# A change to a kernel

A Trainium2 kernel in raw Bass. Each change is traced through the code before it is run; then its result is given, and at the end why.

## The inputs

From the reference program:

~~~python
D_MODEL = 1024
BATCH = 1
SEQ = 256
DEPTH = 2
NORM_EPS = 1e-6
GLA_HEADS = 4
GLA_DV = D_MODEL // 8
GLA_DK = GLA_DV // 2
GLA_LOWRANK = 16
GLA_TAU = 16.0
GLA_CHUNK = 64
NSA_HEADS = 8
NSA_KV_GROUPS = 2
NSA_HEAD_DIM = D_MODEL // 16
CMP_BLOCK = 32
CMP_STRIDE = 16
CMP_HIDDEN = 4 * NSA_HEAD_DIM
SEL_BLOCK = 64
N_SELECT = 8
WINDOW = 512
Q_BLOCK = 128
D_INNER = 2 * D_MODEL
SSM_HEAD_DIM = 64
SSM_HEADS = D_INNER // SSM_HEAD_DIM
SSM_GROUPS = 4
SSM_STATE = 128
CONV_K = 4
SSM_CHUNK = 64
CONV_CH = D_INNER + 2 * SSM_GROUPS * SSM_STATE
FFN_DENSE = ((8 * D_MODEL // 3 + 127) // 128) * 128
N_EXPERTS = 8
TOP_K = 2
FFN_EXPERT = 7 * D_MODEL // 2
N_EVEN = (DEPTH + 1) // 2
N_ODD = DEPTH // 2
HYB_SPLITS = (GLA_HEADS * GLA_DK, GLA_HEADS * GLA_DK, GLA_HEADS * GLA_DV, GLA_LOWRANK, GLA_HEADS * GLA_DV,
              NSA_HEADS * NSA_HEAD_DIM, 6 * NSA_KV_GROUPS * NSA_HEAD_DIM, 3 * NSA_HEADS)
HYB_IN = sum(HYB_SPLITS)
SSM_SPLITS = (D_INNER, CONV_CH, SSM_HEADS)
def setup_inputs(seed=0):
    out = dict(first_inputs(seed))
    for name, value in second_inputs(seed + 1).items():
        if name != "x":
            out[name + "_2"] = value
    return out
def setup_inputs(seed=0):
    import zlib
    import numpy as np
    out = dict(_drawn_inputs(seed))
    spreads = {}
    factors = {'gla_gk_bias': 5.545,
     'nsa_cmp_pe': 5.256,
     'dense_mod_b': 2.887,
     'ssm_conv_b': 4.995,
     'ssm_d': 3.194,
     'moe_mod_b': 2.681,
     'gdn_norm_g_2': 8.0,
     'ffn_conv_b_2': 8.0}
    for name, (base, spread) in spreads.items():
        noise = np.random.default_rng([zlib.crc32(name.encode()), seed]).standard_normal(out[name].shape)
        drawn = base * np.exp(spread * noise) if base else spread * noise
        out[name] = __import__('jax').numpy.asarray(drawn.astype(out[name].dtype))
    for name, factor in factors.items():
        out[name] = (out[name] * factor).astype(out[name].dtype)
    return out
~~~

## The kernel

This version passes the check below. Parts that the changes do not touch are left out, as marked.

~~~python
import numpy as np
import concourse.bass as bass
from concourse import mybir
from concourse.alu_op_type import AluOpType as ALU
from contextlib import ExitStack, contextmanager
F32 = mybir.dt.float32
R32 = mybir.dt.float32r
AF = mybir.ActivationFunctionType
AX = mybir.AxisListType
D = 1024
T = 256
KC = 8
# ... lines 13 to 74 left out
    def up(self, event=None):
        self.n += self.by
        if event is not None:
            self.book.value[self.name, event] = self.n
        return self.sem, self.by
    def mark(self, event):
        self.book.value[self.name, event] = self.n
    def at(self, event):
        if self.book.counting:
            return self.sem, self.book.value.get((self.name, event), 1)
        return self.sem, self.book.value[self.name, event]
# ... lines 86 to 88 left out
    def then_inc(self, *sem):
        return self
DONE = Done()
NOTHING = (None, 0)
# ... lines 93 to 95 left out
    def wait_ge(self, sem, n):
        if n > self.passed.get(sem, 0):
            self.passed[sem] = n
            if self.e:
                self.e.wait_ge(sem, n)
    def matmul(self, o, lhsT, rhs, start=True, stop=True, skip=False):
        return self.e.matmul(o, lhsT, rhs, start=start, stop=stop, skip_group_check=skip) if self.e else DONE
# ... lines 103 to 111 left out
    def tensor_scalar(self, o, a, s1, op0, s2=None, op1=None):
        if not self.e:
            return DONE
        return self.e.tensor_scalar(o, a, s1, None, op0) if op1 is None else self.e.tensor_scalar(o, a, s1, s2, op0, op1)
    def scalar_tensor_tensor(self, o, a, s, b, op0, op1):
        return self.e.scalar_tensor_tensor(o, a, s, b, op0, op1) if self.e else DONE
    def tensor_copy(self, o, i):
        return self.e.tensor_copy(o, i) if self.e else DONE
# ... lines 120 to 131 left out
    def dma_start(self, o, i):
        return self.e.dma_start(o, i) if self.e else DONE
# ... lines 134 to 151 left out
    def __init__(self, i, t, was, signal=None, landed=NOTHING):
        self.i, self.t, self.was, self.landing, self.landed = i, t, was, signal, landed
class Ring:
# ... lines 155 to 160 left out
    def take(self, key, i=None):
        if i is None:
            i, self.next = self.next, (self.next + 1) % len(self.tensors)
        was = self.book.left.get((self.name, self.now[i]), NOTHING)
        assert self.book.counting or self.now[i] is None or was is not NOTHING, (self.now[i], key)
        self.now[i] = key
        self.book.place[self.name, key] = i
        return Place(i, self.tensors[i], was, self.landings[i] if self.landings else None)
    def of(self, key):
        i = self.book.place.get((self.name, key), 0) if self.book.counting else self.book.place[self.name, key]
        landed = self.landings[i].at(key) if self.landings else NOTHING
        return Place(i, self.tensors[i], NOTHING, None, landed)
    def leave(self, key, signal):
        self.book.left[self.name, key] = signal.now()
# ... lines 175 to 180 left out
    def take(self, key):
        i = self.numbers[self.k % len(self.numbers)]
        self.k += 1
        return self.ring.take(key, i)
# ... lines 185 to 203 left out
    def __init__(self, key, of, ks, cs, last, home=None, apart=0):
        self.apart = apart
        self.key, self.of, self.ks, self.cs, self.last, self.home = key, of, ks, cs, last, home
# ... lines 207 to 212 left out
def column_units(key, width, step, start=0, end=None):
    end = end or width
    return [Unit(key, (KC, width), slice(0, KC), slice(x, min(end, x + step)), min(end, x + step) == width) for x in range(start, end, step)]
def row_units(key, width, c0, per, last=True):
# ... lines 217 to 229 left out
class Units:
    def __init__(self, S, name, units, size, stack=None, slots=None, buffers=None, depth=NUNIT):
# ... lines 232 to 234 left out
        self.S, self.name, self.units = S, name, list(units)
# ... lines 236 to 254 left out
    def split_hi(self, e, n):
        u, S = self.units[n], self.S
        s = self.place(u)
        e.wait_ge(*s.landed)
# ... lines 259 to 262 left out
        return self.S.g if n in self.on_gpsimd else self.S.v
    def split_lo(self, e, n):
        u, S = self.units[n], self.S
# ... lines 266 to 275 left out
    def columns(self, e, n, hT, hTl, o, c0=0, w=128):
# ... lines 277 to 283 left out
    def rows(self, e, n, hT, hTl, o, h):
# ... lines 285 to 292 left out
class Stepper:
    def __init__(self, gen):
        self.gen, self.pace, self.calls, self.count, self.done = gen(self), (1, 1), 0, 0, set()
# ... lines 296 to 298 left out
    def step(self):
        self.calls += 1
        if self.calls % self.pace[1] < self.pace[0]:
            self.next()
    def until(self, *what):
        while not self.done.issuperset(what):
            self.step()
# ... lines 306 to 312 stand in the diff
        self.nc, self.io, self.cn, self.out = nc, io, cn, out
# ... lines 314 to 317 left out
        psum = [self.ctx.enter_context(nc.psum_tensor(f"ps{i}", [128, 512], F32)) for i in range(8)]
        self.psum = self.ring("psum", psum)
        self.banks = self.pool(range(8))
        slots = self.sb("slots", [128, NSLOT, SLOT])
        self.slot = [slots[:, i, :] for i in range(NSLOT)]
        self.slots = self.ring("slots", self.slot, "weights")
        self.K = {}
        self.X = self.sb("X", [128, 2, D])
        self.xn = self.sb("xn", [128, 2, D])
# ... lines 327 to 334 left out
    def put(self, at, name, shape, dt=F32):
# ... lines 336 to 361 left out
    def load(self, e, key, src, of, pieces=None, slots=None):
# ... lines 363 to 368 left out
    def columns(self, e, key, w, c0, n, slots=None):
        self.load(e, key, w[:, c0:c0 + n].rearrange("(k p) n -> p k n", p=128), (KC, n), slots=slots)
    def rows(self, e, key, w, r0, n, slots=None):
        self.load(e, key, w[r0:r0 + n * 128, :].rearrange("(f p) n -> p f n", p=128), (n, D), slots=slots)
def norm_scalar(c, e, S, ready):
    e.wait_ge(*c.first.g.at("eps"))
    e.table()
    for h in range(2):
# ... lines 377 to 379 left out
        e.activation(c.rst[:, h:h + 1], c.ssq[:, h:h + 1], AF.Ln, scale=1.0 / D, bias=c.eps[:, :]).then_inc(*S.a.up())
        e.wait_ge(*S.a.now())
        e.activation(c.rst[:, h:h + 1], c.rst[:, h:h + 1], AF.Exp, scale=-0.5).then_inc(*S.a.up(("rst", h)))
def norm_vector(c, e, S, h):
    e.wait_ge(*S.a.at(("rst", h)))
    e.tensor_scalar(c.xn[:, h, :], c.X[:, h, :], c.rst[:, h:h + 1], ALU.mult).then_inc(*S.v.up(("xn", h)))
def turn_tensor(c, e, S, src, ready):
    e.wait_ge(*c.ident_landed.at("ident"))
    for n in range(4):
        h, k0 = n // 2, n % 2 * 4
        ps = c.banks.take((S.name, "turned", n))
# ... lines 391 to 400 left out
def modulated_vector(c, e, S, name, hT, hTl, h):
    s1, s2 = c.s12[name]
    side = c.first if name == "hyb" else c.side
    e.wait_ge(*side.v.at(("mod", name, "cols")))
# ... lines 405 to 407 left out
        ps = c.psum.of((S.name, "turned", n))
# ... lines 409 to 416 left out
def modulated_scalar(c, e, S, name, hT, h):
    s1, s2 = c.s12[name]
    side = c.first if name == "hyb" else c.side
    e.wait_ge(*side.v.at(("mod", name, "cols")))
# ... lines 421 to 427 left out
        ps = c.psum.of((S.name, "turned", n))
# ... lines 429 to 437 left out
        ps = c.psum.of((S.name, "turned", n))
# ... lines 439 to 444 left out
        ps = c.psum.of((S.name, "turned", n))
# ... lines 446 to 448 left out
def project_tensor(c, e, S, U, hi, lo, first, tiles, ready, banks=None, begin=None, after=None):
# ... lines 450 to 494 left out
def project_quarters(c, e, S, U, hi, lo, first, tiles, ready, banks=None, begin=None, after=None, hold=2):
# ... lines 496 to 539 left out
def gated_vector(c, e, S, U, name, then):
    g = c.gates[GATE_SLOT[name]]
    c.side_v.until((name, "rows"))
    e.wait_ge(*c.side.v.at(("gate", name)))
# ... lines 544 to 556 left out
def first(c):
    io, K, X, xn = c.io, c.K, c.X, c.xn
    S = c.first = Stage(c, "first")
    for n in ("causal", "tie", "iota", "before", "ident"):
        c.const(n)
    ones = c.ones = c.sb("ones", [128, 128])
# ... lines 563 to 577 left out
    cols, count = {}, {}
    for block, ps in parts.items():
        count[block] = sum(s.shape[0] for _, s in ps)
        cols[block] = c.sb("v_" + block, [128, count[block]])
        at = 0
# ... lines 583 to 586 left out
    sc, sc_e = c.sb("sc", [128, KC]), c.sb("sc_e", [128, KC])
    c.ssq, c.rst, c.eps = c.sb("ssq", [128, 2]), c.sb("rst", [128, 2]), c.sb("eps", [128, 1])
    gates = c.gates = [c.put(4 * i, f"gate{i}", [128, D]) for i in range(3)]
# ... lines 590 to 592 left out
    macc = c.put(12.5, "macc", [128, D])
    beside = c.put(16.5, "beside", [128, 2, D])
    p3 = c.put(66.5, "p3", [128, 4, D])
    rows = {b: beside[:, 0, i * 128:(i + 1) * 128] for i, b in enumerate(now)}
# ... lines 597 to 602 left out
    side = c.side = Stage(c, "side")
    beside_landed = [c.event_signal(f"beside{i}_landed", 16) for i in range(3)]
# ... lines 605 to 618 left out
    def rows_of(e, b):
        at = 0
        for _, s in parts[b]:
            e.dma_start(rows[b][at:at + s.shape[0], :], s).then_inc(*rows_landed[b].up("rows"))
            at += s.shape[0]
    def scalar(e):
        rows_of(e, "c")
        e.table()
        e.wait_ge(*S.v.at(("cols", "c")))
# ... lines 628 to 630 left out
    def turn(e, b, pool):
        ps = pool.take(("cols", b))
# ... lines 633 to 635 left out
        e.wait_ge(*rows_landed[b].at("rows"))
        e.transpose(ps.t[:, 0:n], rows[b][0:n, :], K["ident"]).then_inc(*S.t.up(("cols", b)))
    def turned(e, b):
        ps = c.psum.of(("cols", b))
        e.wait_ge(*S.t.at(("cols", b)))
        e.tensor_copy(cols[b][:, :], ps.t[:, 0:count[b]]).then_inc(*S.v.up(("cols", b)))
        c.psum.leave(("cols", b), S.v)
    def column_sums(e, sig, acc, ready, name, part, pool, ready4=NOTHING):
        ps = pool.take(("mod", name, part))
        e.wait_ge(*ps.was)
        e.wait_ge(*S.g.at("ones"))
        e.wait_ge(*ready)
        for i in range(8):
            if i == 4:
# ... lines 650 to 655 stand in the diff
        e.wait_ge(*tsig.at(("mod", name, part)))
        e.wait_ge(*S.v.at(("cols", "m")))
        s_ = s1 if part else s2
        e.tensor_tensor(s_[:, :], ps.t[:, 0:8], vec[name + "_mod_b"][:, part * 8:part * 8 + 8], ALU.add).then_inc(*vsig.up(("mod", name, part)))
        c.psum.leave(("mod", name, part), vsig)
        if part:
            e.wait_ge(*vsig.now())
            e.scalar_tensor_tensor(s1[:, :], s1[:, :], 1.0, vec[name + "_norm"], ALU.add, ALU.mult).then_inc(*vsig.up(("mod", name, "cols")))
    def tensor(e):
        for b in now:
            turn(e, b, c.banks)
        column_sums(e, S.t, accs[0], S.v.at(("acc", 0)), "hyb", 0, c.banks)
        turn_tensor(c, e, c.hyb, xn, [c.hyb.v.at(("xn", h)) for h in range(2)])
        column_sums(e, S.t, accs[1], S.v.at(("acc", 1, 0)), "hyb", 1, c.banks, S.v.at(("acc", 1)))
    def vector(e):
# ... lines 671 to 676 left out
        e.tensor_tensor(sc[:, :], sc_e[:, :], vec["c"], ALU.mult).then_inc(*S.v.up("sc"))
        e.wait_ge(*S.v.now())
        for part in range(2):
            held = NOTHING
            for k in range(8):
# ... lines 682 to 690 left out
                else:
                    piece = ("hyb_mod", 2 * part + k // 4)
                    s = c.slots.of(piece)
                    e.wait_ge(*s.landed)
# ... lines 695 to 697 left out
                if k == 0:
                    e.tensor_scalar(acc, x, sc[:, 0:1], ALU.mult).then_inc(*S.v.up(("acc", part)))
                elif part and k == 7:
                    for i in range(2):
                        cs = slice(i * 512, (i + 1) * 512)
                        e.scalar_tensor_tensor(acc[:, cs], x[:, cs], sc[:, k:k + 1], acc[:, cs], ALU.mult, ALU.add).then_inc(*S.v.up(("acc", 1) if i else ("acc", 1, 0)))
                else:
                    e.scalar_tensor_tensor(acc, x, sc[:, k:k + 1], acc, ALU.mult, ALU.add).then_inc(*S.v.up(("acc", part)))
# ... lines 706 to 709 left out
        column_done(e, S.t, S.v, "hyb", 1)
    def gpsimd(e):
        e.memset(ones[:, :], 1.0).then_inc(*S.g.up("ones"))
        e.memset(c.eps[:, :], EPS).then_inc(*S.g.up("eps"))
# ... lines 714 to 730 stand in the diff
            yield
            for n, (part, k) in enumerate(chunks):
# ... lines 733 to 739 stand in the diff
                        if name == "hyb":
                            e.wait_ge(*S.t.at(("cols", later[-1])))
                        if name == "dense":
                            e.wait_ge(*S.t.at(("mod", "hyb", 0)))
                        e.dma_start(gates[slot][:, :], io[name + "_mod_b"][0, 2 * D:3 * D].partition_broadcast(128)).then_inc(*bias_landed[name].up("bias"))
                        yield
                    yield
                    yield
# ... lines 748 to 770 stand in the diff
                    last = side.t.at(("mod", name, part))
                    me.done.add((name, ("cols", part)))
                    continue
                for i in range(2):
                    ps = c.psum.of(("gate", name, i))
                    g = gates[slot][:, i * 512:(i + 1) * 512]
                    e.wait_ge(*side.t.at(("gate", name, i)))
                    e.wait_ge(*bias_landed[name].at("bias"))
                    e.tensor_tensor(g, g, ps.t[:, :], ALU.add).then_inc(*side.v.up(("gate", name)))
                    c.psum.leave(("gate", name, i), side.v)
# ... lines 781 to 805 stand in the diff
    c.vectors_vector = lambda e, i: turned(e, later[i])
    c.side_gpsimd, c.side_vector, c.side_tensor = side_gpsimd, side_vector, side_tensor
    S.sync, S.tensor, S.vector, S.scalar, S.gpsimd = sync, tensor, vector, scalar, gpsimd
    return S
def hybrid(c):
    io, K, X, xn, vec, ones = c.io, c.K, c.X, c.xn, c.vec, c.ones
    F = c.first
    S = c.hyb = Stage(c, "hyb")
# ... lines 814 to 818 left out
    mix = c.sb("mix", [128, 2, D], ph)
# ... lines 820 to 912 left out
        ps = bk1.take(("hyb_vb", j))
# ... lines 914 to 919 left out
        ps = c.psum.of(("hyb_vb", j))
# ... lines 921 to 939 left out
        ps = bk1.take(("hyb_tile", n))
# ... lines 941 to 970 left out
        ps = c.psum.of(("hyb_tile", n))
# ... lines 972 to 996 left out
        ps = None if R <= n < QK or V <= n < Q else c.psum.of(("hyb_tile", n))
# ... lines 998 to 1111 left out
    def gla_vector(e, n):
        if n == Z:
            ps = c.psum.of("gla_z")
            e.wait_ge(*F.v.at(("cols", "a")))
# ... lines 1116 to 1185 left out
    def compressed_tensor(e):
        for j in range(2):
# ... lines 1188 to 1191 left out
            e.wait_ge(*s.landed)
            e.wait_ge(*v.at(("xk", j)))
            for i in range(16):
                m = e.matmul(ps.t[0:30, 0:256], xk[:, j, i, :], w[:, i, :], i == 0, i == 15)
            m.then_inc(*t.up(("hx", j)))
# ... lines 1197 to 1204 stand in the diff
            e.wait_ge(*ps.was)
            e.wait_ge(*v.at("gelu"))
# ... lines 1207 to 1210 left out
        ps = bkc.take("nsa_kcT")
# ... lines 1212 to 1219 left out
        ps = bkc.take("nsa_vct")
# ... lines 1221 to 1237 left out
    def compressed_vector(e):
        for j in range(2):
# ... lines 1240 to 1246 left out
            c.side_v.step()
# ... lines 1248 to 1257 left out
        e.wait_ge(*v.now())
# ... lines 1259 to 1266 stand in the diff
            ps = c.psum.of(("nsa_hid", j))
# ... lines 1268 to 1271 left out
        ps = c.psum.of("nsa_kcT")
# ... lines 1273 to 1279 left out
        ps = c.psum.of("nsa_vct")
# ... lines 1281 to 1293 left out
    def blocks_tensor(e, hf):
        qs = slice(hf * 128, hf * 128 + 128)
        for gi in range(2):
# ... lines 1297 to 1299 left out
            e.wait_ge(*v.at("kcT"))
# ... lines 1301 to 1317 stand in the diff
        for _ in range(2):
# ... lines 1319 to 1323 left out
    def blocks_vector(e, hf):
# ... lines 1325 to 1327 left out
        for gi in range(2):
            ps = c.psum.of(("nsa_Sc", hf, gi))
            e.wait_ge(*t.at(("Sc", hf, gi)))
            for j in range(4):
                hd = gi * 4 + j
# ... lines 1333 to 1340 stand in the diff
        e.wait_ge(*v.now())
# ... lines 1342 to 1353 left out
        ps = c.psum.of(("nsa_pc", hf))
# ... lines 1355 to 1366 stand in the diff
        e.wait_ge(*a.at(("qT", 3)))
        e.wait_ge(*a.at(("kb", br)))
        for hf in range(2):
# ... lines 1370 to 1372 left out
            for gi in range(2):
                for j0 in range(0, 4, per):
                    ps = bks.take(("nsa_s", br, hf, gi, j0))
                    e.wait_ge(*ps.was)
# ... lines 1377 to 1382 stand in the diff
                e.wait_ge(*ps.was)
# ... lines 1384 to 1388 left out
                c.side_t.step()
# ... lines 1390 to 1395 left out
            for hd in range(8):
                gi = hd // 4
# ... lines 1398 to 1403 stand in the diff
        for hf in range(2):
# ... lines 1405 to 1422 left out
    def branch_vector(e, br):
# ... lines 1424 to 1426 left out
        for hf in range(2):
            nk = (hf + 1) * 128
            per = 512 // nk
            for gi in range(2):
                for j0 in range(0, 4, per):
# ... lines 1432 to 1437 left out
                        e.scalar_tensor_tensor(S_[:, hd, 0:nk], K["dist"][:, 256 - nk:256], -SLOPE[hd], ps.t[:, (j - j0) * nk:(j - j0 + 1) * nk], ALU.mult, ALU.add).then_inc(*v.up())
# ... lines 1439 to 1444 stand in the diff
            e.wait_ge(*v.now())
            e.wait_ge(*v.at("gt"))
            e.tensor_tensor(fac_[:, :], sm_[:, :], gt[:, hf, :].rearrange("p (a c) -> p c a", c=3)[:, br + 1, :], ALU.mult).then_inc(*v.up(("fac", br, hf)))
            for hd in range(0, 8, 2):
# ... lines 1449 to 1455 left out
                c.side_v.step()
                yield
            ps = c.psum.of(("nsa_o", br, hf))
            e.wait_ge(*v.at(("fac", br, hf)))
# ... lines 1460 to 1465 stand in the diff
            ps = bt.take(("hyb_mT", k))
# ... lines 1467 to 1476 left out
    def mix_vector(e, ks):
        for k in ks:
            ps = c.psum.of(("hyb_mT", k))
            e.wait_ge(*a.at(("mh", k)))
            e.tensor_tensor(ml[:, k, :], ps.t[:, 0:256], mh[:, k, :].bitcast(F32), ALU.subtract).then_inc(*v.up(("ml", k)))
# ... lines 1482 to 1487 stand in the diff
                tile_tensor(e, n - AHEAD)
            if 4 <= n < 11:
# ... lines 1490 to 1496 stand in the diff
        c.side_banks = c.banks
        c.side_t.until(("hyb", "rows"))
        S.t.mark("end")
    def scalar(e):
        norm_scalar(c, e, S, [c.x_landed.at("x")] * 2)
        modulated_scalar(c, e, S, "hyb", hT, 0)
        U.split_hi(e, 0)
        modulated_scalar(c, e, S, "hyb", hT, 1)
# ... lines 1505 to 1515 left out
        for n in range(8 + AHEAD):
# ... lines 1517 to 1520 left out
            if n == AHEAD + 2:
# ... lines 1522 to 1527 stand in the diff
        U.split_lo(e, 0)
        modulated_low(c, e, S, hT, hTl, 1)
        U.split_lo(e, 1)
        for n in range(AHEAD, NU + AHEAD):
# ... lines 1532 to 1534 left out
                c.vectors_vector(e, n - 4)
# ... lines 1536 to 1545 stand in the diff
            o = mix[:, hf, 512:1024]
            e.wait_ge(*g.at(("nb", hf)))
            e.wait_ge(*v.at(("branch", 1, hf)))
            e.tensor_tensor(o, o, nb[0][:, hf, :], ALU.add).then_inc(*v.up(("mix", hf)))
        for n in range(8 + AHEAD):
            if n < 8:
                O.split_lo(e, n)
            if n >= AHEAD:
                if n == AHEAD:
                    mix_vector(e, range(4))
                c.side_v.step()
                if n == AHEAD + 2:
                    mix_vector(e, range(4, 8))
        c.side_v.until(("hyb", "rows"))
# ... lines 1560 to 1563 left out
    S.sync, S.tensor, S.vector, S.scalar, S.gpsimd = sync, tensor, vector, scalar, gpsimd
# ... lines 1565 to 1586 left out
def dense(c):
    io, X, xn = c.io, c.X, c.xn
    before = c.hyb
    S = c.dense = Stage(c, "dense")
# ... lines 1591 to 1608 left out
        c.side_t.pace = (4, 5)
# ... lines 1610 to 1654 left out
    def early_vector(e):
        U.split_lo(e, 0)
# ... lines 1657 to 1666 left out
        c.side_v.pace = (4, 5)
# ... lines 1668 to 1694 left out
    S.early_vector, S.units, S.down = early_vector, U, NU
    S.sync, S.tensor, S.vector, S.scalar, S.gpsimd = sync, tensor, vector, scalar, gpsimd
    return S
def mamba(c):
    io, K, X, xn, vec, ones, gates = c.io, c.K, c.X, c.xn, c.vec, c.ones, c.gates
    before = c.dense
    S = c.mamba = Stage(c, "ssm")
# ... lines 1702 to 1709 left out
    tiles = [("dt", 0)]
# ... lines 1711 to 1766 left out
    landed = c.event_signal("ssm_consts_landed", 16)
# ... lines 1768 to 1777 left out
    def enter(e):
        before.wait_for(e, "end")
        e.wait_ge(*c.side.v.at(("gate", "moe")))
    def gpsimd(e):
        c.follow(e, "side_end")
        enter(e)
        for i, n in enumerate(("ssm_dt_bias", "ssm_a_log")):
            e.dma_start(dcol[:, i:i + 1], io[n][0].rearrange("(p a) -> p a", a=1)).then_inc(*landed.up("consts"))
        e.dma_start(drow[:, :], io["ssm_d"][0].partition_broadcast(128)).then_inc(*landed.up("consts"))
# ... lines 1787 to 1794 left out
        ps = bx.take(("ssm", n))
# ... lines 1796 to 1814 left out
        ps = c.psum.of(("ssm", n))
# ... lines 1816 to 1825 left out
    def tile_vector(e, n):
        c.side_v.step()
        what, r = tiles[n]
        ps = c.psum.of(("ssm", n))
        if what == "dt":
            e.wait_ge(*landed.at("consts"))
# ... lines 1832 to 1841 left out
            e.wait_ge(*c.first.g.at("ones"))
            e.scan(cmT[:, :], ones[0:32, 0:1].to_broadcast([32, T]), daT[:, :]).then_inc(*v.up("cmT"))
# ... lines 1844 to 1853 left out
    def part_tensor(e, what, i):
        if what == "cols":
# ... lines 1856 to 1862 left out
            m.then_inc(*t.up("cols"))
# ... lines 1864 to 1895 left out
        if what == "sum":
# ... lines 1897 to 1900 left out
            e.matmul(ps.t[:, 0:256], ones[:, :], sq[i % 2][:, :], i % 4 == 0, i % 4 == 3).then_inc(*t.up(("st", i)))
    def part_scalar(e, what, i):
# ... lines 1903 to 1907 left out
        if what == "exp":
            E = EB[i % 2][:, :, :].rearrange("p a s -> p (a s)")
            e.table()
            e.wait_ge(*v.at(("rows", i)))
# ... lines 1912 to 1928 left out
    def part_vector(e, what, i):
        if what == "cols":
            ps = c.psum.of("ssm_cols")
            e.wait_ge(*t.at("cols"))
            e.tensor_copy(dtc[:, :, :].rearrange("p a b -> p (a b)"), ps.t[:, 0:64]).then_inc(*v.up())
            e.tensor_copy(cmc[:, :, :].rearrange("p a b -> p (a b)"), ps.t[:, 64:128]).then_inc(*v.up("cols"))
# ... lines 1935 to 1943 left out
        if what == "rows":
            E = EB[i % 2]
            e.wait_ge(*v.at("cols"))
            if i > 1:
                e.wait_ge(*t.at(("y", i - 2)))
            for k, hd in heads(i):
# ... lines 1950 to 1953 left out
                e.tensor_scalar(E[:, k, 256:384], r[:, 128:256], cmc[:, 1, hd:hd + 1], ALU.subtract, 0.0, ALU.min).then_inc(*v.up(("rows", i)))
# ... lines 1955 to 1994 left out
        c.side_t.pace = (1, 1)
# ... lines 1996 to 1999 left out
        project_tensor(c, e, S, U, yh, yl, OUT, [[k] for k in range(16)], lambda k: v.at(("yl", k // 4)), [[0, 1], [2, 3]],
                       None, lambda e, n: parts(part_tensor, e, OUT + n))
# ... lines 2002 to 2019 left out
    def early_vector(e):
        for n in range(EARLY):
            U.split_lo(e, n)
    def vector(e):
        c.side_v.pace = (1, 1)
# ... lines 2025 to 2034 left out
        e.wait_ge(*landed.at("consts"))
# ... lines 2036 to 2046 left out
    S.early_vector, S.units = early_vector, U
    S.sync, S.tensor, S.vector, S.scalar, S.gpsimd = sync, tensor, vector, scalar, gpsimd
    return S
def experts(c):
    io, K, X, xn, ones, gates = c.io, c.K, c.X, c.xn, c.ones, c.gates
    before = c.mamba
# ... lines 2053 to 2092 left out
    def at(n):
        return n // PER, n % PER
# ... lines 2095 to 2115 left out
        if step in (2, 3):
# ... lines 2117 to 2138 left out
        if step in (3, 4):
# ... lines 2140 to 2161 left out
        ps = ubanks.take((S.name, "hT", x, j))
# ... lines 2163 to 2168 left out
        ps = c.psum.of((S.name, "hT", x, j))
# ... lines 2170 to 2176 left out
        ps = c.psum.of((S.name, "hT", x, j))
# ... lines 2178 to 2277 left out
    def summed_vector(e, S, x):
        e.wait_ge(*c.side.v.at(("gate", "moe")))
# ... lines 2280 to 2317 left out
        ps = c.banks.take("moe_logits")
# ... lines 2319 to 2326 left out
        ps = c.banks.take("moe_pos")
# ... lines 2328 to 2342 left out
        ps = c.psum.of("moe_logits")
# ... lines 2344 to 2365 left out
        ps = c.psum.of("moe_pos")
# ... lines 2367 to 2423 left out
    def early_vector(e):
        for n in range(EARLY):
            U.split_lo(e, n)
# ... lines 2427 to 2464 left out
    M.early_vector = early_vector
    return M
def layer(c, l):
    io, K, X, xn, ones, vec = c.io, c.K, c.X, c.xn, c.ones, c.vec
    before = c.again if l == 0 else c.layer0
    S = Stage(c, f"layer{l}")
    if l == 0:
        c.layer0 = S
# ... lines 2473 to 2476 left out
        c.layer1 = S
# ... lines 2478 to 2481 left out
    def at(kb, name, shape, dt=F32):
        return c.put(B + kb, f"{name}{l}", shape, dt)
# ... lines 2484 to 2509 left out
    tiles = [("ab", 0)]
# ... lines 2511 to 2609 left out
    def gpsimd(e):
        if l == 0:
            c.moe.wait_for(e, "end")
# ... lines 2613 to 2627 left out
        for i, n in enumerate(("ln1_g_2", "ln1_b_2")):
            e.dma_start(lnr[:, i, :], io[n][l].partition_broadcast(128)).then_inc(*rows_landed.up("rows"))
# ... lines 2630 to 2632 left out
        for i, n in enumerate(("ln2_g_2", "ln2_b_2")):
            e.dma_start(lnr[:, i, :], io[n][l].partition_broadcast(128)).then_inc(*rows2_landed.up("rows"))
# ... lines 2635 to 2644 left out
    def tile_tensor(e, n):
        what, r = tiles[n]
        if what in ("v", "z"):
            for h in range(2):
                ps = c.psum.of(key(what, h)) if r else bx.take(key(what, h))
                e.wait_ge(*ps.was)
                U.rows(e, n, hT, hTl, ps.t[:, :], h).then_inc(*t.up((what, h)))
# ... lines 2652 to 2689 left out
        ps = c.psum.of(key(what, r))
# ... lines 2691 to 2700 left out
        ps = pool.take(key(what))
# ... lines 2702 to 2705 left out
    def part_tensor(e, what, *i):
        i = i[0] if len(i) == 1 else i
        if what == "cols":
# ... lines 2709 to 2713 left out
            m.then_inc(*t.up("cols"))
# ... lines 2715 to 2893 left out
        ps = c.psum.of(key(what))
# ... lines 2895 to 2897 left out
    def part_vector(e, what, *i):
# ... lines 2899 to 2919 left out
        if what == "cols":
            ps = c.psum.of(key("cols"))
            e.wait_ge(*t.at("cols"))
            e.tensor_copy(col[:, :, :].rearrange("p h c -> p (h c)"), ps.t[:, 0:128]).then_inc(*v.up("cols"))
            c.psum.leave(key("cols"), v)
        if what == "decay":
            ps = c.psum.of(key("decay", i))
            e.wait_ge(*t.at(("decay", i)))
            e.wait_ge(*v.at("cols"))
# ... lines 2929 to 2992 left out
        if what == "px":
            for h in range(2):
                hs = slice(h * 4, h * 4 + 4)
                for name, x, done in (("XP", Xi, "X0"), ("PX", Xt, "Xt")):
# ... lines 2997 to 2999 left out
                    e.wait_ge(*v.at((done, i - 1, h)))
                    e.wait_ge(*t.at((name, i, h)))
                    e.tensor_tensor(flat(x[:, hs, :]), flat(x[:, hs, :]), ps.t[:, :], ALU.subtract).then_inc(*v.up((done, i, h)))
# ... lines 3003 to 3121 left out
    def post_scalar(e, which):
        e.table()
        for h in range(2):
            e.wait_ge(*v.at((which, "mv", h)))
            e.activation(rs_[:, h:h + 1], mv[:, h, 1:2], AF.Ln, bias=ln_eps[:, :]).then_inc(*a.up())
            e.wait_ge(*a.now())
            e.activation(rs_[:, h:h + 1], rs_[:, h:h + 1], AF.Exp, scale=-0.5).then_inc(*a.up((which, "rst", h)))
    def post_vector(e, which, units, landed, h):
# ... lines 3130 to 3138 left out
        e.bn_aggr(mv[:, h, :], st[:, h, :, :].rearrange("p a b -> p (a b)")).then_inc(*v.up((which, "mv", h)))
        e.wait_ge(*v.now())
        e.wait_ge(*landed.at("rows"))
        for i in range(2):
# ... lines 3143 to 3145 left out
            e.wait_ge(*a.at((which, "rst", h)))
            e.scalar_tensor_tensor(X[:, h, cs], xn[:, h, cs], rs_[:, h:h + 1], lnr[:, 1, cs], ALU.mult, ALU.add).then_inc(*v.up((which, h, i)))
# ... lines 3148 to 3160 left out
        turn_tensor(c, e, S, X, [in_ready(h, i) for h in range(2) for i in range(2)])
# ... lines 3162 to 3166 left out
        project_quarters(c, e, S, O, mh, ml, 0, [[k] for k in range(8)], lambda k: v.at(("ml", k)), None,
                       lambda e: mix_tensor(e, range(4)), lambda e, n: mix_tensor(e, range(4, 8) if n == 2 else ()))
# ... lines 3169 to 3190 left out
    def early_scalar(e):
        if l == 0:
            c.moe.wait_for(e, "end")
# ... lines 3194 to 3199 left out
    def early_vector(e):
        if l == 0:
            c.moe.wait_for(e, "end")
            before.wait_for(e, "end")
        e.wait_ge(*g.at("between"))
        for n in range(EARLY):
            U.split_lo(e, n)
# ... lines 3207 to 3213 left out
    def scalar(e):
# ... lines 3215 to 3232 left out
        e.wait_ge(*c.layer0.g.at("ln_eps"))
# ... lines 3234 to 3264 left out
    def vector(e):
# ... lines 3266 to 3314 left out
        if l == 0:
            c.layer1.early_vector(e)
        for h in range(2):
            post_vector(e, "X2", FU, rows2_landed, h)
    S.x_event, S.ffn, S.early_vector, S.early_scalar, S.early_gpsimd = "X2", FU, early_vector, early_scalar, early_gpsimd
    S.sync, S.tensor, S.vector, S.scalar, S.gpsimd = sync, tensor, vector, scalar, gpsimd
    return S
def program(nc, io, cn, out):
    c = Kit(nc, io, cn, out)
    stages = [first(c), hybrid(c), dense(c), mamba(c), experts(c)] + [layer(c, l) for l in range(2)]
    x_out = c.event_signal("out_landed", 16)
    last = stages[-1].result
    def sync(e):
        for s in stages:
            s.sync(e)
        for h in range(2):
            e.wait_ge(*last.v.at((last.x_event, h)))
        e.dma_start(out[0].rearrange("(h p) d -> p h d", p=128), c.X[:, :, :]).then_inc(*x_out.up("out"))
        e.wait_ge(*x_out.at("out"))
    def tensor(e):
        c.side_t = Stepper(lambda me: c.side_tensor(e, me))
        for s in stages:
            s.tensor(e)
    def vector(e):
        c.side_v = Stepper(lambda me: c.side_vector(e, me))
        for s in stages:
# ... lines 3341 to 3349 left out
    for engine in (sync, tensor, vector, scalar, gpsimd):
# ... lines 3351 to 3374 left out
def kernel(**inputs):
# ... lines 3376 to 3379 left out
    for n in NAMES:
        a = np.ascontiguousarray(inputs[n])
        arrays["in_" + n] = a
        io[n] = nc.dram_tensor("in_" + n, a.shape, mybir.dt.float32, kind="ExternalInput").ap()
# ... lines 3384 to 3390 left out
~~~

## The check

Each version is built for the chip and then run in the instruction-level simulator with its race detector on. The run must end, and the outputs must be finite and agree with the reference within bounds. A version can fail by a data race, a semaphore race, a deadlock, NaN or inf, wrong values, a read of memory that it has not written, or a refusal by the build. The simulator fills memory that was never written with NaN and refuses most reads of bytes that still belong to an earlier tile.

## Change 1, to the kernel above

~~~diff
--- before.py
+++ after.py
@@ -306,7 +306,8 @@
     def to(self, count):
         while self.count < count:
             self.next()
-SIDE = (("hyb", 0, 2, (2,)), ("dense", 1, 2, (0, 1, 2)), ("ssm", 2, 2, (0, 1, 2)), ("moe", 0, 0, (0, 1, 2)))
+SIDE = (("hyb", 0, 2, (2,)), ("dense", 1, 2, (2,)), ("dense", 1, 2, (0, 1)), ("ssm", 2, 2, (0, 1, 2)), ("moe", 0, 0, (0, 1, 2)))
+LINES = (("dense", (0, 1)),)
 GATE_SLOT = {"hyb": 0, "dense": 1, "ssm": 2, "moe": 0}
 class Kit:
     def __init__(self, nc, io, cn, out):
@@ -650,6 +651,24 @@
                 e.wait_ge(*ready4)
             m = e.matmul(ps.t[:, i:i + 1], acc[:, i * 128:(i + 1) * 128], ones[:, 0:1])
         m.then_inc(*sig.up(("mod", name, part)))
+    def lines_tensor(e, name, part, k, x, landed):
+        if k == 0:
+            ps = c.side_banks.take(("lines", name, part))
+            e.wait_ge(*ps.was)
+        ps = c.psum.of(("lines", name, part))
+        e.wait_ge(*S.v.at("sc"))
+        e.wait_ge(*landed.at((name, part, k)))
+        for i, r in enumerate((0, 64)):
+            m = e.matmul(ps.t[r:r + 1, :], sc[:, k:k + 1], x[:, i * 512:(i + 1) * 512], k == 0, k == KC - 1)
+        m.then_inc(*side.t.up((name, part, k)))
+    def lines_to_columns(e, name, part):
+        ps = c.side_banks.take(("mod", name, part))
+        e.wait_ge(*ps.was)
+        e.wait_ge(*S.g.at("ones"))
+        e.wait_ge(*side.v.at(("lines", name, part)))
+        for i in range(8):
+            m = e.matmul(ps.t[:, i:i + 1], macc[0:1, i * 128:(i + 1) * 128], ones[0:1, 0:1])
+        m.then_inc(*side.t.up(("mod", name, part)))
     def column_done(e, tsig, vsig, name, part):
         s1, s2 = s12[name]
         ps = c.psum.of(("mod", name, part))
@@ -714,17 +733,17 @@
     def jobs():
         for name, slot, third, which in SIDE:
             chunks = [(p, k) for p in which for k in range(KC)]
-            yield name, slot, [beside[:, 0, :], beside[:, 1, :], gates[third][:, :]], chunks
+            yield name, (name, which) in LINES, slot, [beside[:, 0, :], beside[:, 1, :], gates[third][:, :]], chunks
     def side_gpsimd(e, me):
         free = [S.t.at(("cols", now[-1])), NOTHING, S.t.at(("mod", "hyb", 1))]
-        for name, slot, bufs, chunks in jobs():
+        for name, by_lines, slot, bufs, chunks in jobs():
             w = io[name + "_mod_w"][0]
             if name == "moe":
                 free[2] = c.hyb.v.at("gated")
             def get(n):
                 part, k = chunks[n]
                 e.wait_ge(*free[n % 3])
-                e.dma_start(bufs[n % 3], w[k * 128:(k + 1) * 128, part * D:(part + 1) * D]).then_inc(*beside_landed[n % 3].up((name, n)))
+                e.dma_start(bufs[n % 3], w[k * 128:(k + 1) * 128, part * D:(part + 1) * D]).then_inc(*beside_landed[n % 3].up((name,) + chunks[n]))
             get(0)
             yield
             get(1)
@@ -733,7 +752,7 @@
                 if n + 2 < len(chunks):
                     get(n + 2)
                 yield
-                free[n % 3] = side.v.at((name, n))
+                free[n % 3] = (side.t if by_lines else side.v).at((name, part, k))
                 if k == KC - 1:
                     if part == 2:
                         e.wait_ge(*free[2])
@@ -748,23 +767,31 @@
                     me.done.add((name, "rows" if part == 2 else ("cols", part)))
     def side_vector(e, me):
         last = NOTHING
-        for name, slot, bufs, chunks in jobs():
+        for name, by_lines, slot, bufs, chunks in jobs():
             yield
             yield
             for n, (part, k) in enumerate(chunks):
                 yield
-                e.wait_ge(*beside_landed[n % 3].at((name, n)))
-                if k == 0:
-                    e.wait_ge(*last)
-                    e.tensor_scalar(macc[:, :], bufs[n % 3], sc[:, 0:1], ALU.mult).then_inc(*side.v.up((name, n)))
-                else:
-                    e.wait_ge(*side.v.at((name, n - 1)))
-                    e.scalar_tensor_tensor(macc[:, :], bufs[n % 3], sc[:, k:k + 1], macc[:, :], ALU.mult, ALU.add).then_inc(*side.v.up((name, n)))
+                if not by_lines:
+                    e.wait_ge(*beside_landed[n % 3].at((name, part, k)))
+                    if k == 0:
+                        e.wait_ge(*last)
+                        e.tensor_scalar(macc[:, :], bufs[n % 3], sc[:, 0:1], ALU.mult).then_inc(*side.v.up((name, part, k)))
+                    else:
+                        e.wait_ge(*side.v.at((name, part, k - 1)))
+                        e.scalar_tensor_tensor(macc[:, :], bufs[n % 3], sc[:, k:k + 1], macc[:, :], ALU.mult, ALU.add).then_inc(*side.v.up((name, part, k)))
                 if k < KC - 1:
                     continue
                 if part == 2:
                     yield
                 yield
+                if by_lines:
+                    ps = c.psum.of(("lines", name, part))
+                    e.wait_ge(*side.t.at((name, part, k)))
+                    e.wait_ge(*last)
+                    for i, r in enumerate((0, 64)):
+                        e.tensor_copy(macc[0:1, i * 512:(i + 1) * 512], ps.t[r:r + 1, :]).then_inc(*side.v.up(("lines", name, part)))
+                    c.psum.leave(("lines", name, part), side.v)
                 yield
                 if part < 2:
                     column_done(e, side.t, side.v, name, part)
@@ -781,25 +808,31 @@
                 last = side.t.at(("gate", name, 1))
                 me.done.add((name, "rows"))
     def side_tensor(e, me):
-        for name, slot, bufs, chunks in jobs():
+        for name, by_lines, slot, bufs, chunks in jobs():
             yield
             yield
             for n, (part, k) in enumerate(chunks):
                 yield
+                if by_lines:
+                    lines_tensor(e, name, part, k, bufs[n % 3], beside_landed[n % 3])
                 if k < KC - 1:
                     continue
                 if part == 2:
                     yield
                 yield
                 yield
+                if by_lines:
+                    lines_to_columns(e, name, part)
+                    me.done.add((name, ("cols", part)))
+                    continue
                 if part < 2:
-                    column_sums(e, side.t, macc, side.v.at((name, n)), name, part, c.side_banks)
+                    column_sums(e, side.t, macc, side.v.at((name, part, k)), name, part, c.side_banks)
                     me.done.add((name, ("cols", part)))
                     continue
                 for i in range(2):
                     ps = c.side_banks.take(("gate", name, i))
                     e.wait_ge(*ps.was)
-                    e.wait_ge(*side.v.at((name, n)))
+                    e.wait_ge(*side.v.at((name, part, k)))
                     e.matmul(ps.t[:, :], ones[:, :], macc[:, i * 512:(i + 1) * 512]).then_inc(*side.t.up(("gate", name, i)))
                 me.done.add((name, "rows"))
     c.vectors_tensor = lambda e, i, pool: turn(e, later[i], pool)
@@ -1197,8 +1230,8 @@
             c.slots.leave(("hyb_w1", j), t)
             c.side_t.step()
             yield
-        c.side_t.step()
         for _ in range(3):
+            c.side_t.step()
             yield
         for j in range(2):
             ps = bkc.take(("nsa_hid", j))
@@ -1259,8 +1292,8 @@
         e.reciprocal(z, z).then_inc(*v.up())
         e.wait_ge(*v.now())
         e.tensor_tensor(x, x, z, ALU.mult).then_inc(*v.up("gelu"))
-        c.side_v.step()
         for _ in range(3):
+            c.side_v.step()
             yield
         e.wait_ge(*g.at("hid0"))
         for j in range(2):
@@ -1301,17 +1334,20 @@
             for j in range(4):
                 m = e.matmul(ps.t[:, j * 16:(j + 1) * 16], qT[gi * 64:gi * 64 + 64, j, qs], kcT[gi * 64:gi * 64 + 64, :])
             m.then_inc(*t.up(("Sc", hf, gi)))
+            c.side_t.step()
             yield
         ps = bkc.take(("nsa_pc", hf))
         e.wait_ge(*ps.was)
         e.wait_ge(*v.at(("pcm", hf)))
         e.transpose(ps.t[:, 0:128], small[hf][4][:, :], K["ident"]).then_inc(*t.up(("pc", hf)))
+        c.side_t.step()
         yield
         ps = bkc.take(("nsa_oc", hf))
         e.wait_ge(*ps.was)
         e.wait_ge(*v.at("vbd"))
         e.wait_ge(*v.at(("PTc", hf)))
         e.matmul(ps.t[:, :], small[hf][5][:, :], vbd[:, :, :].rearrange("p a d -> p (a d)")).then_inc(*t.up(("oc", hf)))
+        c.side_t.step()
         yield
     def blocks_scalar(e, hf):
         Sc = small[hf][0]
@@ -1333,8 +1369,10 @@
                 e.scalar_tensor_tensor(Sc_[:, hd, :], K["distc"][:, hf * 16:(hf + 1) * 16], -SLOPE[hd], ps.t[:, j * 16:(j + 1) * 16], ALU.mult, ALU.add).then_inc(*v.up())
             c.psum.leave(("nsa_Sc", hf, gi), v)
             if gi == 0:
+                c.side_v.step()
                 yield
         mine = v.now()
+        c.side_v.step()
         yield
         e.wait_ge(*mine)
         e.tensor_reduce(mxc[:, :], Sc, ALU.max, negate=True).then_inc(*v.up())
@@ -1355,12 +1393,14 @@
         e.wait_ge(*t.at(("pc", hf)))
         e.tensor_copy(PTc[:, :], ps.t[:, 0:128]).then_inc(*v.up(("PTc", hf)))
         c.psum.leave(("nsa_pc", hf), v)
+        c.side_v.step()
         yield
         ps = c.psum.of(("nsa_oc", hf))
         e.wait_ge(*v.at(("facc", hf)))
         e.wait_ge(*t.at(("oc", hf)))
         e.tensor_tensor(nb[0][:, hf, :].rearrange("p (a d) -> p a d", d=64), ps.t[:, :].rearrange("p (a d) -> p a d", d=64), bc(facc[:, :], 2, 64), ALU.mult).then_inc(*v.up(("nb0", hf)))
         c.psum.leave(("nsa_oc", hf), v)
+        c.side_v.step()
         yield
     def branch_tensor(e, br):
         bks, S_, PT_ = bkb[br], Sb[br], PTb[br]
@@ -1377,6 +1417,7 @@
                     for j in range(j0, j0 + per):
                         m = e.matmul(ps.t[:, (j - j0) * nk:(j - j0 + 1) * nk], qT[gi * 64:gi * 64 + 64, j, qs], kb[br][gi * 64:gi * 64 + 64, 0:nk])
                     m.then_inc(*t.up(("s", br, hf, gi, j0)))
+                c.side_t.step()
                 yield
             for hd in range(0, 8, 2):
                 ps = bks.take(("nsa_p", br, hf, hd))
@@ -1398,6 +1439,7 @@
                 for k in range(hf + 1):
                     m = e.matmul(ps.t[:, hd * 64:(hd + 1) * 64], PT_[:, hd, k, :], vb[br][:, k, gi * 64:gi * 64 + 64], k == 0, k == hf)
             m.then_inc(*t.up(("o", br, hf)))
+            c.side_t.step()
             yield
     def branch_scalar(e, br):
         S_, PT_, mx_, sm_ = Sb[br], PTb[br], mxb[br], smb[br]
@@ -1439,6 +1481,7 @@
                     c.psum.leave(("nsa_s", br, hf, gi, j0), v)
                 e.wait_ge(*v.now())
                 e.tensor_reduce(mx_[:, gi * 4:gi * 4 + 4], S_[:, gi * 4:gi * 4 + 4, 0:nk], ALU.max, negate=True).then_inc(*v.up(("max", br, hf, gi)))
+                c.side_v.step()
                 yield
             e.wait_ge(*a.at(("p", br, hf, 7)))
             e.reciprocal(sm_[:, :], sm_[:, :]).then_inc(*v.up())
@@ -1460,6 +1503,7 @@
             e.wait_ge(*t.at(("o", br, hf)))
             e.tensor_tensor(dst[:, hf, :].rearrange("p (a d) -> p a d", d=64), ps.t[:, :].rearrange("p (a d) -> p a d", d=64), bc(fac_[:, :], 2, 64), ALU.mult).then_inc(*v.up(("branch", br, hf)))
             c.psum.leave(("nsa_o", br, hf), v)
+            c.side_v.step()
             yield
     def mix_tensor(e, ks):
         for k in ks:
@@ -1482,6 +1526,7 @@
             c.psum.leave(("hyb_mT", k), v)
     def tensor(e):
         c.side_banks = bs
+        c.side_t.pace = (3, 5)
         e.wait_ge(*v.at(("HT", 7)))
         for n in range(NU + AHEAD):
             if n >= AHEAD:
@@ -1490,7 +1535,10 @@
                 c.vectors_tensor(e, n - 4, bs)
             gla_tensor(e, n)
         S.t.mark("in_end")
+        c.side_t.until(("hyb", "rows"))
+        c.side_t.pace = (1, 1)
         weave(branch_tensor(e, 0), branch_tensor(e, 1), blocks(e, 0, compressed_tensor, blocks_tensor), blocks(e, 1, None, blocks_tensor))
+        c.side_t.until(("dense", ("cols", 1)))
         c.side_banks = bs2
         project_quarters(c, e, S, O, mh, ml, 0, [[k] for k in range(8)], lambda k: v.at(("ml", k)), [[4, 5], [6, 7]],
                        lambda e: mix_tensor(e, range(4)), lambda e, n: mix_tensor(e, range(4, 8) if n == 2 else ()))
@@ -1522,6 +1570,7 @@
                 mix_scalar(e, range(4, 8))
         S.a.mark("end")
     def vector(e):
+        c.side_v.pace = (3, 5)
         modulated_vector(c, e, S, "hyb", hT, hTl, 0)
         modulated_vector(c, e, S, "hyb", hT, hTl, 1)
         modulated_low(c, e, S, hT, hTl, 0)
@@ -1536,10 +1585,13 @@
             if n >= AHEAD:
                 tile_vector(e, n - AHEAD)
             gla_vector(e, n)
+        c.side_v.until(("hyb", "rows"))
+        c.side_v.pace = (1, 1)
         c.lead("hyb_in")
         S.v.mark("in_end")
         S.wait_for(e, "in_end")
         weave(branch_vector(e, 0), branch_vector(e, 1), blocks(e, 0, compressed_vector, blocks_vector), blocks(e, 1, None, blocks_vector))
+        c.side_v.until(("dense", ("cols", 1)))
         c.lead("hyb_attention")
         v.mark("attention_end")
         for hf in range(2):
~~~

### Trace

1. Hunks in order.
- `SIDE` splits dense into `(2,)` and `(0, 1)`; `LINES` names the second.
- `lines_tensor` and `lines_to_columns` are new: one PSUM bank with rows 0 and 64, `sc`, `beside`/`gates[2]` as moving operand, row 0 of `macc`, signal `side.t`.
- `jobs` and `side_gpsimd`: new key `(name, part, k)`; the buffer release comes from `side.t` for lines.
- `side_vector`: no multiply for lines, two copies PSUM to `macc[0:1]`, then `column_done`.
- `side_tensor`: calls the new helpers.
- Attention generators: more `side_t.step()` and `side_v.step()`.
- Hybrid `tensor`/`vector`: pace (3,5), `until(("hyb","rows"))`, pace (1,1), `until(("dense",("cols",1)))`.

2. Are the products the same? The old path forms `macc[p, c] = sum_k sc[p,k]*w[k*128+p, c]` and sums over p with `ones`. The new one contracts p in `sc[:, k:k+1]` against `x[:, i*512:(i+1)*512]`, k = 0..7. Output is [1, 512], 2048 bytes, exactly a bank. `lines_to_columns` multiplies `macc[0:1, i*128:(i+1)*128]` (K=1, M=128) by `ones[0:1, 0:1]`, so column i, partition p holds entry i*128+p. That is the layout of `column_sums`, and all eight columns are written before `column_done` reads `ps.t[:, 0:8]`.

3. Do the two open groups in one bank spoil each other? At k=0 the matmul to row 0 starts and then the one to row 64 starts. The Trainium skill's PSUM page says the clear covers the bank times the 32-partition quadrants written. Row 0 is quadrant 0 and row 64 is quadrant 2, so the second start leaves the first's bits. k=1..7 accumulate and k=7 stops both. Rows 0 and 64 are also legal column tile starts. Any builder check on groups is not printed; the regions are disjoint.

4. Are the copies legal? `e.tensor_copy(macc[0:1, ...], ps.t[r:r+1, :])` has one PSUM input, fp32, starting at partition 0 or 64, and an SBUF output at partition 0. Both starts are quadrant starts and the offsets 0 and 2048 bytes are aligned. There is no two-input SBUF instruction here.

5. Who writes each operand first? `sc` is covered by `e.wait_ge(*S.v.at("sc"))`; x by `landed.at((name, part, k))`; `ones` by `S.g.at("ones")`; the `macc` row by `side.v.at(("lines", name, part))`, an event whose value is that of the second copy because `up` overwrites the entry. Only row 0 of `macc` is then read.

6. Buffer reuse. Dense rows: n = 0..7 in buffers 0,1,2,0,1,2,0,1. `free` persists, so the lines job's `get(0)` waits on n=6's key and `get(1)` on n=7's; buffer 2 waits on n=5's. In lines, `get(n+2)` at n uses buffer (n+2)%3 = (n-1)%3, released by chunk n-1's `side.t`. The increment sits on the second matmul; the tensor engine page gives matmuls completing in program order, so the first has read too. The last trip is n=15, buffer 0. ssm's `get(0)` then waits on dense (1,7) through `side.t`. Keys `(dense,2,k)`, `(dense,0,k)`, `(dense,1,k)` are distinct, and no key of `side.t` collides with `("mod",...)` or `("gate",...)`.

7. `macc` reuse. Removed waits: the `last` wait on k==0 goes for lines, but a `wait_ge(*last)` stands before the copies. For part 0 `last` is the dense gate matmul i=1, for part 1 it is `("mod","dense",0)`, and ssm k=0 waits on `("mod","dense",1)`. Closed.

8. Dense rows now come earlier: is `gates[1]` still in use? The bias DMA keeps `e.wait_ge(*S.t.at(("mod", "hyb", 0)))`, and the gate adds wait on `bias_landed`. For hyb rows, `S.t.at(("cols", later[-1]))` is met by `vectors_tensor` in the loop before `until`. For ssm, `gates[2]` is both buffer and gate; the wait on `free[2]` remains.

9. PSUM bank hold. `lines_tensor` keeps a bank of `bs` over eight chunks. Could another take rotate onto it? The printed users of `bs` are `vectors_tensor` and the side jobs. The vectors end before the `until`, and lines come after 13 steps of hyb rows and 13 of dense rows. With pace (3,5) the in-phase would need more than about 40 calls to reach lines; the number of calls there is left out. In lines, even a one-bank pool works: `("mod", ...)` waits for `leave(("lines", ...), side.v)`, which the copy gives without needing that matmul. `side_banks` changes to `bs2` only after `until(("dense", ("cols", 1)))`, so no group straddles the change.

10. Do the step counts match? The lines job gives 2 + 16 + 2*2 = 22 yields on gpsimd, tensor and vector; dense rows 2+8+3 = 13 on each. With chunk 7 at step q, tensor does matmul k=7 at q, vector copies at q+1, tensor turns to columns at q+2 and vector runs `column_done` at q+2. No cycle exists inside the side job.

11. Could the weave cross these waits? Steps per generator: a branch has 2 `gi` + 4 pairs + 1 output = 7 per half on both engines; blocks have 4 per half on both; compressed has 2+3 on both. Equal totals: 28+8+5 = 41, against 35 side steps, and the `until` takes any rest. Outside the `for _ in range(3)` loops, each new step on tensor follows the issued matmul, and each on vector follows the operation that consumed it. At equal alignment tensor step c needs vector step c-1, which needs only earlier tensor work. A vector-only yield within `blocks_vector` (lines 1342 to 1353 left out) could let tensor lead by one or two steps near the two turns. The printed lines show no such lead.

12. The hyb rows job that the in-phase `until(("hyb","rows"))` on vector asks for waits for tensor's gate matmuls; tensor reaches its own `until` after main work that needs only vector work issued before. After it, pace (1,1) makes `calls % 1 < 1` always true, so both engines step on every call. gpsimd's `follow` points are left out. `c.lead("hyb_in")` and `c.lead("hyb_attention")` both come after the `until` calls, so the recorded count covers the DMAs needed if gpsimd follows them before its late work, such as `("nb", hf)`.

13. Weighing: data flow, buffer reuse, PSUM quadrants and keys all close on printed lines. The riskiest new access is the DMA over a `beside` buffer that the tensor engine now reads, closed by `free[n % 3] = (side.t if by_lines else side.v).at((name, part, k))`. What remains is a possible cycle through the weave or gpsimd's order, which no printed line shows. The forecast is a pass, with deadlock as the main alternative.

Verdict before the run: it passes the check (chance of passing: 68 in 100).

### Result

The version passed the check. It also gave the right result on a Trainium2 chip.

## Why change 1 passed

A near version failed with a data race:

~~~text
PsumBankConflict: PSUM bank conflict (core 0): PE WRITE(ps7) and the earlier PE WRITE(ps7) both use PSUM bank 7, partitions 0-31, and nothing orders them: the earlier instruction is PE instruction #656 and engine PE is only synchronized with PE instructions through #648. PSUM collision: two Tensor Engine matmuls from different row tiles (stationary operands at SBUF partitions 0 and 64, tiling mode 32x128) write the same PSUM bank quadrant (partitions 0-127 and 0-127) without ordering. The PE array runs different row tiles of one tiling mode concurrently; on trn2 this is NRT error 1004 (PSUM_COLLISION) at 4 or more fp32 columns per matmul and silently wrong sums at 1-2 columns.
[cut]
~~~

From that version to this one (the hunks that bear on the fault; 18 others are left out):

~~~diff
--- before.py
+++ after.py
@@ -669,6 +668,5 @@
         e.wait_ge(*side.v.at(("lines", name, part)))
         for i in range(8):
-            r = i // 4 * 64
-            m = e.matmul(ps.t[:, i:i + 1], macc[r:r + 1, i % 4 * 128:(i % 4 + 1) * 128], ones[r:r + 1, 0:1])
+            m = e.matmul(ps.t[:, i:i + 1], macc[0:1, i * 128:(i + 1) * 128], ones[0:1, 0:1])
         m.then_inc(*side.t.up(("mod", name, part)))
     def column_done(e, tsig, vsig, name, part):
@@ -792,6 +790,6 @@
                     e.wait_ge(*side.t.at((name, part, k)))
                     e.wait_ge(*last)
-                    for r in (0, 64):
-                        e.tensor_copy(macc[r:r + 1, 0:512], ps.t[r:r + 1, :]).then_inc(*side.v.up(("lines", name, part)))
+                    for i, r in enumerate((0, 64)):
+                        e.tensor_copy(macc[0:1, i * 512:(i + 1) * 512], ps.t[r:r + 1, :]).then_inc(*side.v.up(("lines", name, part)))
                     c.psum.leave(("lines", name, part), side.v)
                 yield
~~~

The place that could most easily break is the turn from line to columns. In `lines_to_columns` eight matmuls write neighbouring columns of one bank, `ps.t[:, i:i + 1]`, with a one-row stationary operand, so the start partition of that operand picks the row tile. The line that keeps it right is `macc[0:1, i * 128:(i + 1) * 128]`: all eight use row tile 0. It is possible because the copies write both halves to `macc[0:1, i * 512:(i + 1) * 512]`.

The near version copied the halves to `macc[r:r + 1, 0:512]` and read them with `r = i // 4 * 64`. Matmuls 0 to 3 then sat at partition 0 and 4 to 7 at partition 64, in one bank, with no wait between. The message names stationary operands at partitions 0 and 64, mode 32x128 and bank ps7. It does not name the code lines; of the lines printed as differing, only the matmuls of `lines_to_columns` fit it: K=1 and M=128 give that mode and outputs on partitions 0-127.

The rule stands in the message and in the PSUM page of the Trainium skill: different row tiles of one tiling mode may not write one bank quadrant unordered. At one column each, both give silently wrong sums (the near version on a chip: not run).

`lines_tensor` also uses rows 0 and 64, but as output partitions of K=128 matmuls. Those are column tiles in separate quadrants, which the same page allows.

The trace in hindsight. The forecast was right. Step 2 gives K=1, M=128 and step 5 notes that only row 0 of `macc` is read, but neither draws the row-tile rule from it, so the real risk closes only by its facts. Step 3 rightly settles the two open groups by quadrants. Step 13 ranks the `beside` DMA as riskiest; the near run points to the stationary rows instead.

Recounted: 13 steps for a rows job, 22 for lines, 35 together, 41 steps in the weave.

Steps 9, 11 and 12 rested on left-out lines: the members of `bs`, the yields in `blocks_vector`, and the `follow` points. The pass settles their bank and deadlock doubts for this build in the simulator; the chip run separately gave the right result.

To carry over. When a change adds matmuls with few contraction rows into one PSUM bank, check the start partition of each stationary operand: unordered writes from different row tiles of one tiling mode collide there, while different output quadrants of one bank do not.
